# A change to a kernel

A Trainium2 kernel in raw Bass. Each change is traced through the code before it is run; then its result is given, and at the end why.

## The inputs

From the reference program:

~~~python
D_MODEL = 1024
BATCH = 1
SEQ = 1024
DEPTH = 1
GRID_W = 64
CTX_LEN = 256
MLA_HEADS = 8
QK_NOPE = 128
QK_ROPE = 64
V_DIM = 128
Q_LORA = 384
KV_LORA = 256
ROPE_BASE = 10000.0
ROPE_PAIRS = QK_ROPE // 4
Q_BLOCK = 128
ATTN_SCALE = (QK_NOPE + QK_ROPE) ** -0.5
MLA_WIDTH = MLA_HEADS * V_DIM
ML_HEADS = 4
ML_INNER = 1024
ML_HEAD_DIM = ML_INNER // ML_HEADS
QKV_BLOCK = 4
QKV_NBLK = ML_INNER // QKV_BLOCK
CONV_W = 5
CHUNK = 128
N_EXPERTS = 16
EXPERT_FF = 1024
CAP_FACTOR = 2
EPS = 1e-6
IN_SIZES = (Q_LORA, KV_LORA, QK_ROPE, ML_INNER, ML_INNER, D_MODEL, D_MODEL)
IN_DIM = Q_LORA + KV_LORA + QK_ROPE + 2 * ML_INNER + 2 * D_MODEL
DEPTH_2 = 2
D_MIX = D_MODEL
W_F = D_MIX // 4
W_ATT = D_MIX // 4
W_CONV = D_MIX // 4
W_POOL = D_MIX // 4
HEAD_DIM = 64
N_HEADS = W_ATT // HEAD_DIM
N_KV_HEADS = N_HEADS // 2
GQA = N_HEADS // N_KV_HEADS
KV_DIM = N_KV_HEADS * HEAD_DIM
ATT_SCALE = HEAD_DIM ** -0.5
ROPE_FREQS = HEAD_DIM // 4
ROPE_THETA = 10000.0
F_HEADS = 4
def setup_inputs(seed=0):
    out = dict(first_inputs(seed))
    for name, value in second_inputs(seed + 1).items():
        if name != "x":
            out[name + "_2"] = value
    return out
def setup_inputs(seed=0):
    import zlib
    import numpy as np
    out = dict(_drawn_inputs(seed))
    spreads = {}
    factors = {'ctx': 5.923,
     'c_ctx': 4.805,
     'b_mod': 3.984,
     'norm1': 8.0,
     'q_norm': 8.0,
     'w_uq': 4.228,
     'kv_norm': 8.0,
     'conv_b': 8.0,
     'ml_norm': 8.0,
     'ml_skip': 8.0,
     'norm2': 8.0,
     'final_norm': 2.93,
     'ctx_2': 8.0,
     'c_ctx_2': 6.458,
     'b_mod_2': 2.769,
     'q_gain_2': 23.506,
     'k_gain_2': 23.594,
     'conv_b_2': 42.648,
     'pool_scale_2': 10.571}
    for name, (base, spread) in spreads.items():
        noise = np.random.default_rng([zlib.crc32(name.encode()), seed]).standard_normal(out[name].shape)
        drawn = base * np.exp(spread * noise) if base else spread * noise
        out[name] = __import__('jax').numpy.asarray(drawn.astype(out[name].dtype))
    for name, factor in factors.items():
        out[name] = (out[name] * factor).astype(out[name].dtype)
    return out
~~~

## The kernel

This version passes the check below. Parts that the changes do not touch are left out, as marked.

~~~python
from contextlib import ExitStack
import numpy as np
import concourse.bass as bass
from concourse import mybir
F32 = mybir.dt.float32
FR = mybir.dt.float32r
I32 = mybir.dt.int32
U32 = mybir.dt.uint32
ALU = mybir.AluOpType
ACT = mybir.ActivationFunctionType
AX = mybir.AxisListType
ds = bass.ds
P = 128
BANK = 512
D = 1024
KD = D // P
N_LAT, N_CTX = 1024, 256
N_ALL = N_CTX + N_LAT
LT, CT = N_LAT // P, N_CTX // P
# ... lines 20 to 23 left out
HEADS, NOPE, ROPE, VD = 8, 128, 64, 128
# ... lines 25 to 31 left out
N_EXP, FF = 16, 1024
CAP = 2 * N_LAT // N_EXP
FT = FF // P
# ... lines 35 to 39 left out
T_Q, T_K, T_V, T_ZA, T_UF, T_ZF, T_B, T_C, T_H, T_ZC, T_UP, T_ZP = 0, 2, 3, 4, 6, 8, 10, 12, 14, 16, 18, 20
# ... lines 41 to 86 left out
    def sb(self, name, shape, dt=F32):
        return self.enter_context(self.nc.sbuf_tensor(f"{self.tag}_{name}", shape, dt))
    def ps(self, name, shape, dt=F32):
        return self.enter_context(self.nc.psum_tensor(f"{self.tag}_{name}", shape, dt))
    def sem(self, name):
        self.sems.append(self.nc.alloc_semaphore(f"{self.tag}_{name}"))
        return self.sems[-1]
# ... lines 94 to 100 left out
        self.eng, self.sem, self.n, self.base = eng, sem, 0, 0
# ... lines 102 to 105 left out
def accumulate(nc, out, pairs):
    last = len(pairs) - 1
    for n, (lhsT, rhs) in enumerate(pairs):
        mm = nc.tensor.matmul(out, lhsT, rhs, start=n == 0, stop=n == last)
    return mm
# ... lines 111 to 113 left out
    return bass.AP(tensor=ap.tensor, offset=ap.offset, ap=[[0, parts]] + [list(x) for x in ap.ap])
def modulation(nc, g):
    io = g.io
    RING = 6
    MOD_N = 2 * 6 * D
    with Phase(nc, "mod") as ph:
        raw = ph.sb("raw", [P, 2, P])
# ... lines 121 to 125 left out
        tp = ph.ps("tp", [P, 2, BANK])
# ... lines 127 to 130 left out
        w_in = [ph.sem(f"w_in{j}") for j in range(RING)]
# ... lines 132 to 135 left out
        first = [(io["norm1"], 8), (io["q_norm"], 3), (io["kv_norm"], 2), (io["conv_b"], 8), (io["ml_norm"], 8),
                 (io["ml_skip"], 8), (io["conv_w"], 40)]
# ... lines 138 to 227 left out
def normed_transposed(nc, g, tag, segments, norm, mod, at_shift, at_scale, hT, low=None, scratch=None):
    with Phase(nc, tag) as ph:
# ... lines 230 to 237 left out
        SLOTS = 4
        tp = ph.ps("tp", [P, SLOTS, 2, BANK])
# ... lines 240 to 330 left out
    io = g.io
# ... lines 332 to 338 left out
        ps = ph.ps("ps", [P, 2, BANK])
        w_in, cs_in = ph.sem("w_in"), ph.sem("cs_in")
# ... lines 341 to 429 left out
    io = g.io
# ... lines 431 to 447 left out
        high, sum_ready, qp_high, qp_ready = ph.sem("high"), ph.sem("sum_ready"), ph.sem("qp_high"), ph.sem("qp_ready")
# ... lines 449 to 482 left out
                def load(head, j, first):
                    if not first:
                        b, earlier = use(head - 1, PROJ - 1)
                        sp.wait_ge(full[b], earlier + 1)
                    q_cols = io["w_uq"].rearrange("(k p) n -> p k n", p=P)
                    kv_cols = io["w_ukv"].rearrange("(k p) n -> p k n", p=P)
                    sp.dma_start(wq[:, :, 0:QK], q_cols[:, :, ds(head * QK, QK)]).then_inc(wt_in, 16)
                    sp.dma_start(wq[:, :, QK:], q_cols[:, :, ds(head * QK + NOPE, ROPE)]).then_inc(wt_in, 16)
                    sp.dma_start(wkv[:], kv_cols[:, :, ds(head * (NOPE + VD), NOPE + VD)]).then_inc(wt_in, 16)
# ... lines 492 to 553 left out
                def one(head, j, first):
                    project(head, j)
                    if first:
                        for t in range(LAG):
                            scores(head, t, j)
                    for h, t in steps(head, first):
                        scores(head, (t + LAG) % LT, j)
                        pe.wait_ge(p_ready, h * LT + t + 1)
                        turn(h, t, 0)
                        turn(h, t, 1)
                        if first and t == 0:
                            turn(h, t, 2)
                        else:
                            pj = j if h is head and t > 0 else 1 - j
                            turn(h, t, 2, output(before(h, t)[1], pj))
# ... lines 569 to 616 left out
                def one(head, j, first):
                    copy_projections(head, j)
                    if first:
                        exp(head, 0)
                    for h, t in steps(head, first):
                        exp(*after(h, t))
                        copy_turned(h, t, 0)
                        copy_turned(h, t, 1)
                        copy_turned(h, t, 2, None if first and t == 0 else before(h, t))
# ... lines 626 to 672 left out
                def one(head, j, first):
                    split(head, j)
                    if first:
                        maximum(head, 0)
                    for h, t in steps(head, first):
                        maximum(*after(h, t))
                        normalise(h, t)
# ... lines 680 to 685 left out
def credit(eng, sem, n):
    eng.sem_inc(sem, n)
def stream_weights(sp, view, w, w_in, tile_done, segs, width=P):
# ... lines 689 to 709 left out
    io = g.io
# ... lines 711 to 713 left out
        ps = ph.ps("ps", [P, 2, 2, BANK])
        w_in = [ph.sem(f"w_in{j}") for j in range(2)]
# ... lines 716 to 720 left out
                stream_weights(sp, io["w_in"].rearrange("(k p) n -> p k n", p=P), w, w_in, tile_done, segs)
# ... lines 722 to 751 left out
def inner(nc, g):
    io = g.io
    with Phase(nc, "inn") as ph:
        w = ph.sb("w", [P, 2, KD, P])
        cv = ph.sb("cv", [P, 2, W_PAD])
        ps = ph.ps("ps", [P, 2, 3, BANK])
        w_in = [ph.sem(f"w_in{j}") for j in range(2)]
# ... lines 759 to 763 left out
        with nc.Block() as block:
            @block.sync
            def _(sp):
                stream_weights(sp, io["w_in"].rearrange("(k p) n -> p k n", p=P), w, w_in, tile_done, segs)
# ... lines 768 to 802 left out
            def _(dve):
# ... lines 804 to 806 left out
                with dve.Fori(0, KD // 2) as i:
                    for j in range(2):
# ... lines 809 to 811 left out
                        for tp in range(TAPS):
                            src = g.xm[:, ds(t, 1), tp:tp + n_out].rearrange("p o n -> p (o n)")
# ... lines 814 to 821 left out
    io = g.io
# ... lines 823 to 827 left out
        ps = ph.ps("ps", [P, 2, BANK])
# ... lines 829 to 894 left out
def gate_rows(nc, g):
    io = g.io
    with Phase(nc, "gro") as ph:
# ... lines 898 to 907 left out
        tp = ph.ps("tp", [P, 2, BANK])
# ... lines 909 to 915 left out
        with nc.Block() as block:
# ... lines 917 to 962 left out
            def _(dve):
# ... lines 964 to 994 left out
                flat = colp[:].rearrange("p u q r -> p (u q r)")
# ... lines 996 to 1007 left out
def mlstm(nc, g):
    io = g.io
    with Phase(nc, "mls") as ph:
# ... lines 1011 to 1027 left out
        dn = ph.sb("dn", [P, 4, 2])
# ... lines 1029 to 1031 left out
        S, H, U = sb_, hb, ub
# ... lines 1033 to 1061 left out
        with nc.Block() as block:
# ... lines 1063 to 1158 left out
            def _(act):
                act.sem_inc(free[0], 1)
                act.sem_inc(free[1], 1)
                with act.Fori(0, ML_HEADS // 2) as i:
                    for j in range(2):
                        head = 2 * i + j
                        for n, (dst, parts) in enumerate(projections(j)):
                            if n % 2 == 0:
                                act.wait_ge(full[0], head * (PU // 2) + n // 2 + 1)
                                src = U[:, 0, 0, :] if n < 8 else U[:, 0, 0, :].rearrange("p (a n) -> p a n", a=2)
# ... lines 1169 to 1180 left out
            def _(dve):
# ... lines 1182 to 1184 left out
                with dve.Fori(0, ML_HEADS // 2) as i:
# ... lines 1186 to 1188 left out
                    for j in range(2):
                        head = 2 * i + j
                        dve.wait_ge(ld[j], 64 * (i + 1))
                        for n, (dst, parts) in enumerate(projections(j)):
                            if n % 2 == 1:
                                dve.wait_ge(full[1], head * (PU // 2) + n // 2 + 1)
                                src = U[:, 0, 1, :] if n < 8 else U[:, 0, 1, :].rearrange("p (a n) -> p a n", a=2)
                                dve.tensor_copy(dst, src).then_inc(free[1], 1)
                        for u in range(NT):
# ... lines 1198 to 1220 left out
                            if u >= CT:
# ... lines 1222 to 1232 left out
                                for d in range(2):
                                    c = tile_of(u, d) - CT
                                    dst = g.hs[:, c, ds(head * DH, DH)]
                                    first = u - CT < LT // 2
# ... lines 1237 to 1243 left out
def readout(nc, g):
    io = g.io
    with Phase(nc, "rdo") as ph:
# ... lines 1247 to 1252 left out
        tp = ph.ps("tp", [P, 4, BANK])
        ps = ph.ps("ps", [P, 2, 2, BANK])
# ... lines 1255 to 1258 left out
        w_in = [ph.sem(f"w_in{j}") for j in range(2)]
# ... lines 1260 to 1357 left out
def merge(nc, g):
    io = g.io
    with Phase(nc, "mrg") as ph:
# ... lines 1361 to 1365 left out
        h2 = ph.sb("h2", [P, 2, D])
# ... lines 1367 to 1371 left out
        tp = ph.ps("tp", [P, 2, BANK])
        lg = ph.ps("lg", [P, BANK])
        at = ph.ps("at", [P, BANK])
# ... lines 1375 to 1381 left out
        with nc.Block() as block:
# ... lines 1383 to 1396 left out
            def _(pool):
                for n in range(LT):
                    pool.wait_ge(h2_done, n + 1)
                    pool.dma_start(g.x1[n * P:(n + 1) * P, :], x[:, n % 2, :]).then_inc(stored[n % 2], 16)
                    pool.dma_start(g.h2[n * P:(n + 1) * P, :], h2[:, n % 2, :]).then_inc(stored[n % 2], 16)
# ... lines 1402 to 1404 left out
            def _(pe):
# ... lines 1406 to 1412 left out
                def route_tile(n):
# ... lines 1414 to 1422 left out
                    accumulate(nc, lg[:, 0:N_EXP], [(h2T[:, n % 2, k * P:(k + 1) * P], wr[:, k, :])
                                                    for k in range(KD)]).then_inc(logits, 1)
                def turn_aff(n):
                    pe.wait_ge(aff, n + 1)
                    pe.wait_ge(aff_c, n)
                    pe.transpose(at[0:N_EXP, 0:P], pr[:, n % 2, :], g.ident[:]).then_inc(aff_t, 1)
# ... lines 1429 to 1438 left out
            def _(act):
                def probabilities(n):
                    j = n % 2
                    act.wait_ge(nmax, n + 1)
                    act.activation(pr[:, j, :], lg[:, 0:N_EXP], ACT.Exp, bias=st[:, j, 4:5],
                                   accum_out=st[:, j, 5:6]).then_inc(exped, 1)
                for n in range(LT):
# ... lines 1446 to 1452 left out
                    for b in range(2):
                        act.wait_ge(turned, 2 * n + b + 1)
                        act.activation(h2T[:, j, b * BANK:(b + 1) * BANK], tp[:, b, :], ACT.Copy).then_inc(h2t_done, 1)
                probabilities(LT - 1)
            @block.vector
            def _(dve):
# ... lines 1459 to 1461 left out
                def softmax(n):
# ... lines 1463 to 1466 left out
                    step(dve.tensor_reduce(st[:, j, 6:7], lg[:, 0:N_EXP], AX.X, ALU.max))
# ... lines 1468 to 1471 left out
                def copy_aff(n):
                    dve.wait_ge(aff_t, n + 1)
                    dve.tensor_copy(g.affT[:, n * P:(n + 1) * P], at[0:N_EXP, 0:P]).then_inc(aff_c, 1)
                for n in range(LT):
# ... lines 1476 to 1479 left out
                    step(dve.tensor_tensor(h2[:, j, :], acc[:, j].rearrange("p c n -> p (c n)"), g1[:], ALU.mult))
                    dve.wait_ge(x_in[j], 16 * (n // 2 + 1))
                    dve.tensor_tensor(x[:, j, :], x[:, j, :], h2[:, j, :], ALU.add).then_inc(x1_done, 1)
                    dve.wait_ge(squared, n + 1)
                    dve.tensor_scalar(st[:, j, 1:2], st[:, j, 0:1], 1.0 / D, EPS, ALU.mult, ALU.add).then_inc(var_done, 1)
                    dve.wait_ge(root_done, n + 1)
                    step(dve.reciprocal(st[:, j, 3:4], st[:, j, 2:3]))
                    step(dve.scalar_tensor_tensor(h2[:, j, :], x[:, j, :], st[:, j, 3:4], a2[:], ALU.mult, ALU.mult))
                    dve.tensor_tensor(h2[:, j, :], h2[:, j, :], b2[:], ALU.add).then_inc(h2_done, 1)
                    if n:
# ... lines 1490 to 1500 stand in the diff
        val = ph.sb("val", [N_EXP, CAP])
        idx = ph.sb("idx", [N_EXP, CAP], U32)
        idf = ph.sb("idf", [N_EXP, CAP])
        zero = ph.sb("zero", [P, D])
        tp = ph.ps("tp", [P, BANK])
        dve_step, found, turned, cleared, stored = (ph.sem(n) for n in (
            "dve_step", "found", "turned", "cleared", "stored"))
# ... lines 1508 to 1515 stand in the diff
                pool.wait_ge(cleared, 1)
                for n in range(LT):
                    pool.dma_start(g.moe[n * P:(n + 1) * P, :], zero[:]).then_inc(stored, 16)
                pool.wait_ge(stored, 16 * LT)
            @block.vector
            def _(dve):
                step = Steps(dve, dve_step)
                src = g.affT
                for r in range(CAP // 8):
                    cur = g.affT[:, :] if r == 0 else work[:, (r - 1) % 2, :]
                    a = slice(8 * r, 8 * r + 8)
# ... lines 1527 to 1529 left out
                dve.tensor_copy(idf[:], idx[:]).then_inc(found, 1)
                dve.wait_ge(turned, 1)
                step(dve.tensor_copy(g.gval[:], tp[:, 0:N_EXP]))
                step(dve.tensor_copy(g.gidx[:], tp[:, N_EXP:2 * N_EXP]))
            @block.tensor
            def _(pe):
                pe.wait_ge(found, 1)
# ... lines 1537 to 1668 stand in the diff
        g2, fn = ph.sb("g2", [P, D]), ph.sb("fn", [P, D])
        x = ph.sb("x", [P, LT, D])
        y = ph.sb("y", [P, LT, D])
        junk = ph.sb("junk", [P, 2, D])
        st = ph.sb("st", [P, LT, 4])
        loaded = ph.sem("loaded")
        x_in = [ph.sem(f"x_in{n}") for n in range(LT)]
        names = ("x2_done", "squared", "var_done", "root_done", "out_done", "dve_step", "stored")
        x2_done, squared, var_done, root_done, out_done, dve_step, stored = (ph.sem(n) for n in names)
        with nc.Block() as block:
            @block.sync
            def _(sp):
                sp.dma_start(g2[:], spread(g.modrow[0, 5 * D:6 * D])).then_inc(loaded, 16)
                for n in range(LT):
                    sp.dma_start(x[:, n, :], g.x1[n * P:(n + 1) * P, :]).then_inc(x_in[n], 16)
                    sp.dma_start(y[:, n, :], g.moe[n * P:(n + 1) * P, :]).then_inc(x_in[n], 16)
# ... lines 1685 to 1718 left out
def over_tiles(eng, segs, body):
    base = 0
    for col, pairs, chunks in segs:
        for j in range(2):
            body(base + j, j, chunks, col + j * P)
        if pairs > 1:
            with eng.Fori(0, pairs - 1) as i:
# ... lines 1726 to 1729 left out
def parts_of(nc, g, l, last):
    io = g.io
    KH = KD // 2
    with Phase(nc, f"pr{l}") as ph:
        raw = ph.sb("raw", [P, 2, KH, P])
        wh, wl = ph.sb("wh", [P, 2, KH, P], FR), ph.sb("wl", [P, 2, KH, P], FR)
        ps = ph.ps("ps", [P, 2, 3, BANK])
        w_in = [ph.sem(f"w_in{h}") for h in range(2)]
        high, low, used, read_out = (ph.sem(n) for n in ("high", "low", "used", "read_out"))
        segs = [(0, 1, LAT_CHUNKS), (2 * P, 1, ALL_CHUNKS), (4 * P, 9, LAT_CHUNKS)] if last else [(0, 11, ALL_CHUNKS)]
        with nc.Block() as block:
            @block.sync
            def _(sp):
                view = io["w_in_2"][l].rearrange("(h k p) n -> h p k n", p=P, h=2)
                def load(t, j, chunks, col):
                    for h in range(2):
                        wait_count(sp, low, 2 * t + h - 1)
                        sp.dma_start(raw[:, h], view[h][:, :, ds(col, P)]).then_inc(w_in[h], 16)
                over_tiles(sp, segs, load)
            @block.tensor
            def _(pe):
                def multiply(t, j, chunks, col):
                    wait_count(pe, read_out, t - 1)
                    for h in range(2):
                        pe.wait_ge(low, 2 * t + h + 1)
                        for c, (c0, cn) in enumerate(chunks):
                            cols = slice(c0, c0 + cn)
# ... lines 1757 to 1763 left out
                        mm.then_inc(used, 1)
                over_tiles(pe, segs, multiply)
            @block.scalar
            def _(act):
                prev = []
                def read(t, j, chunks):
# ... lines 1770 to 1772 left out
                    act.activation(g.parts[:, ds(t, 1), N_CTX:].rearrange("p o n -> p (o n)"),
                                   ps[:, j, 0:2, :].rearrange("p c n -> p (c n)"), ACT.Copy).then_inc(read_out, 1)
                def step(t, j, chunks, col):
                    for h in range(2):
                        act.wait_ge(w_in[h], 16 * (t + 1))
                        wait_count(act, used, 2 * t + h - 1)
                        act.activation(wh[:, h], raw[:, h], ACT.Copy).then_inc(high, 1)
# ... lines 1780 to 1784 left out
                act.wait_ge(used, 2 * tiles)
                read(tiles - 1, 1, prev[0])
            @block.vector
            def _(dve):
                def step(t, j, chunks, col):
                    for h in range(2):
                        dve.wait_ge(high, 2 * t + h + 1)
                        dve.tensor_tensor(wl[:, h], raw[:, h], wh[:, h].bitcast(F32), ALU.subtract).then_inc(low, 1)
                over_tiles(dve, segs, step)
def queries_keys(nc, g, l, last):
    io = g.io
# ... lines 1796 to 1799 left out
        ps = ph.ps("ps", [P, 2, BANK])
# ... lines 1801 to 1853 left out
def attention_2(nc, g, l, last):
    with Phase(nc, f"at{l}") as ph:
        raw = ph.sb("raw", [P, N_ALL])
# ... lines 1857 to 1868 left out
        scored, maxed, bias_ready, exped, inv_ready, p_ready, raw_in, high, low, z_done, y_done = (
# ... lines 1870 to 1883 left out
        def half(h):
            return slice((h % 2) * HD, (h % 2) * HD + HD)
        with nc.Block() as block:
            @block.sync
            def _(sp):
                for i, (what, h) in enumerate(loads):
                    if i:
                        sp.wait_ge(low, i)
                    for side in range(2):
                        src = g.parts[h * HD:(h + 1) * HD, T_K, :] if what == "k" else \
# ... lines 1894 to 1896 left out
            def _(pe):
# ... lines 1898 to 1910 left out
                def scores(n):
# ... lines 1912 to 1916 left out
                    for c0 in range(0, keys, BANK):
                        cols = slice(c0, min(c0 + BANK, keys))
# ... lines 1919 to 1925 left out
                for n, (h, q0, keys) in enumerate(items):
# ... lines 1927 to 1930 left out
                    for c, (t0, tn) in enumerate(gs):
                        more = n - 1 if c == len(gs) - 1 and n else None
# ... lines 1933 to 2024 left out
def fourier(nc, g, l, name):
    io = g.io
# ... lines 2027 to 2029 left out
    with Phase(nc, f"f{name}{l}") as ph:
# ... lines 2031 to 2037 left out
        flat = bank[:].rearrange("p f s h n -> p (f s h) n")
# ... lines 2039 to 2109 left out
def conv_pool(nc, g, l, streams):
    io = g.io
    CP, PP = 1, 8
    with Phase(nc, f"cp{l}") as ph:
        tc = ph.sb("tc", [P, N_ALL + 3 * CP])
        yc = ph.sb("yc", [P, N_ALL])
        up = ph.sb("up", [P, N_ALL + 3 * PP])
# ... lines 2117 to 2120 left out
        ps = ph.ps("ps", [P, 2, BANK])
        zeroed, loaded, z_done, d_done, y_done, up_ready = (ph.sem(n) for n in (
# ... lines 2123 to 2130 left out
        with nc.Block() as block:
# ... lines 2132 to 2157 left out
            def _(dve):
                step = Steps(dve, dve_step)
                dve.wait_ge(loaded, 16 * (len(streams) + 4))
                for j in range(2):
                    dve.wait_ge(up_ready, j + 1)
                    src, w = up, 1
                    for q in range(2 * j + 2):
# ... lines 2165 to 2172 left out
                        src, w = dst, 2 * w
# ... lines 2174 to 2203 left out
            def _(pe):
                pe.wait_ge(loaded, 16 * (len(streams) + 4))
                for n, (j, (c0, cn)) in enumerate(jobs):
# ... lines 2207 to 2209 left out
                    accumulate(nc, ps[:, n % 2, 0:cn], [(pw[:, j, :], dd[:, j, c0:c0 + cn])]).then_inc(full, 1)
def project_out(nc, g, l, jobs):
    io = g.io
    with Phase(nc, f"po{l}") as ph:
        w = g.wo
        gate = ph.sb("gate", [P, 2, D])
# ... lines 2216 to 2221 left out
        multiplied, y_done, out_done = ph.sem("multiplied"), ph.sem("y_done"), ph.sem("out_done")
        tiles = [(src[t * P:(t + 1) * P, :], dst[t * P:(t + 1) * P, :], s, col + t * P)
                 for src, dst, s, col, n in jobs for t in range(n)]
        with nc.Block() as block:
            @block.sync
            def _(sp):
                for s in range(2):
                    a = (48 + l * 24 + 16) * P
                    sp.dma_start(gate[:, s, :], spread(g.modrow[s, a:a + D])).then_inc(loaded, 16)
                for n, (src, _, _, _) in enumerate(tiles):
                    if n >= 2:
                        sp.wait_ge(out_done, n - 1)
                    sp.dma_start(x[:, n % 2, :], src).then_inc(x_in[n % 2], 16)
# ... lines 2235 to 2242 left out
            def _(pe):
                pe.wait_ge(g.wo_in, 16)
                for n, (_, _, _, col) in enumerate(tiles):
                    if n >= 2:
                        pe.wait_ge(y_done, n - 1)
# ... lines 2248 to 2252 left out
            def _(dve):
                dve.wait_ge(loaded, 32)
                for n, (_, _, s, _) in enumerate(tiles):
# ... lines 2256 to 2259 left out
                    dve.tensor_tensor(y[:, j, :], acc[:, j].rearrange("p c n -> p (c n)"), gate[:, s, :],
                                      ALU.mult).then_inc(y_done, 1)
                    dve.wait_ge(x_in[j], 16 * (n // 2 + 1))
                    dve.wait_ge(y_done, n + 1)
                    dve.tensor_tensor(y[:, j, :], y[:, j, :], x[:, j, :], ALU.add).then_inc(out_done, 1)
def layer(nc, g, l, sb):
    last = l == 1
    x, xc = (g.xb, g.xcb) if last else (g.xa, g.io["ctx_2"])
    streams = [("lat", N_CTX, N_LAT)] if last else [("ctx", 0, N_CTX), ("lat", N_CTX, N_LAT)]
    with ExitStack() as outer:
        g.parts = sb("parts", [P, D_IN2 // P, N_ALL], outer, tag=f"l{l}")
        flat = g.parts[:].rearrange("p t n -> p (t n)")
        with ExitStack() as projecting:
            high, g.hT_low = (sb(n, [P, KD, N_ALL], projecting, dt=FR, tag=f"l{l}") for n in ("h_high", "h_low"))
# ... lines 2274 to 2283 left out
        with Phase(nc, f"wo{l}") as wo:
            g.wo, g.wo_in = flat[:, 0:KD * D].rearrange("p (k n) -> p k n", n=D), wo.sem("wo_in")
# ... lines 2286 to 2292 left out
def program(nc, io, out):
    g = Shared()
    g.io, g.out = io, out
    with ExitStack() as whole:
        def sb(name, shape, stack=whole, dt=F32, tag="g"):
            return stack.enter_context(nc.sbuf_tensor(f"{tag}_{name}", shape, dt))
        def dram(name, shape, dt=F32):
            return nc.dram_tensor("g_" + name, shape, dt).ap()
        g.ident, g.rev, g.ones, g.block64, g.rot = (sb(n, [P, P]) for n in ("ident", "rev", "ones", "block64", "rot"))
# ... lines 2302 to 2314 left out
        g.h2 = dram("h2", [N_LAT, D])
        g.moe = dram("moe", [N_LAT, D])
# ... lines 2317 to 2320 left out
        with ExitStack() as first:
            g.hT = sb("hT", [P, KD, N_ALL], first)
            normed_transposed(nc, g, "n1", [(io["ctx"], CT // 2, 1, 0), (io["x"], LT // 2, 0, N_CTX)],
                              g.pa[:, PA_NORM1:PA_NORM1 + KD], g.mod1, 0, KD, g.hT)
            with ExitStack() as att:
                g.ql = sb("ql", [P, QL, N_LAT], att)
                g.kl = sb("kl", [P, KL, N_ALL], att)
                g.kpe_hi = sb("kpe_hi", [P, N_ALL], att, FR)
                g.kpe_lo = sb("kpe_lo", [ROPE, N_ALL], att, FR)
# ... lines 2330 to 2335 left out
            with ExitStack() as ml:
                g.gts = sb("gts", [P, NT, 16], ml)
                g.cols = sb("cols", [P, NT, 6, 4, 2], ml)
# ... lines 2339 to 2347 left out
                gate_rows(nc, g)
            g.hs = sb("hs", [P, LT, D], first)
            mlstm(nc, g)
            readout(nc, g)
        with ExitStack() as moe:
            g.affT = sb("affT", [N_EXP, N_LAT], moe)
            g.gval = sb("gval", [P, N_EXP], moe)
# ... lines 2355 to 2362 stand in the diff
        for l in range(2):
            layer(nc, g, l, sb)
_IN = ["x", "c", "ctx", "c_ctx", "w_mod", "b_mod", "norm1", "w_in", "q_norm", "w_uq", "kv_norm", "w_ukv", "conv_w",
       "conv_b", "w_qblk", "w_kblk", "w_vblk", "w_gate", "b_gate", "ml_norm", "ml_skip", "w_out", "norm2", "w_router",
       "w_e_gate", "w_e_up", "w_e_down", "final_norm", "c_2", "ctx_2", "c_ctx_2", "w_mod_2", "b_mod_2", "norm_g_2",
       "w_in_2", "q_gain_2", "k_gain_2", "w_fourier_2", "conv_w_2", "conv_b_2", "pool_w_2", "pool_scale_2", "w_out_2"]
_FLAT = {"c", "b_mod", "norm1", "q_norm", "kv_norm", "conv_w", "conv_b", "b_gate", "ml_norm", "ml_skip", "norm2",
         "c_2", "b_mod_2", "norm_g_2", "conv_w_2", "conv_b_2", "pool_scale_2"}
_DROP = {"x", "ctx", "w_mod", "w_in", "w_uq", "w_ukv", "w_qblk", "w_kblk", "w_vblk", "w_gate", "w_out", "w_router",
         "w_e_gate", "w_e_up", "w_e_down", "ctx_2"}
# ... lines 2373 to 2376 left out
    arrays, io = {}, {}
    def give(name, a):
        arrays[f"in_{name}"] = a
        io[name] = nc.dram_tensor(f"in_{name}", a.shape, mybir.dt.from_np(a.dtype), kind="ExternalInput").ap()
# ... lines 2381 to 2389 left out
~~~

## The check

Each version is built for the chip and then run in the instruction-level simulator with its race detector on. The run must end, and the outputs must be finite and agree with the reference within bounds. A version can fail by a data race, a semaphore race, a deadlock, NaN or inf, wrong values, a read of memory that it has not written, or a refusal by the build. The simulator fills memory that was never written with NaN and refuses most reads of bytes that still belong to an earlier tile. The race detector takes semaphore waits and drains, with what follows from them, as order. Queue order serves between TensorE's matmuls and transposes, except in the row-tile case below; on another engine it does not order a compute instruction's write after an earlier compute instruction's read, whatever the distance. It also counts as data races, when nothing orders them, two engines on one PSUM bank and 32-partition quadrant, reads included; two matmuls from different row tiles of one tiling mode into one bank and quadrant; and two Pool instructions in which different Q7 cores both read or both write the same 16 partitions, the cores being counted from each operand's start partition. A wait on an engine's compute instruction covers its earlier compute instructions. Most reads of SBUF or PSUM bytes last written under another tensor's name are refused, padding included.

## Change 1, to the kernel above

~~~diff
--- before.py
+++ after.py
@@ -1490,11 +1490,18 @@
                         softmax(n - 1)
                 softmax(LT - 1)
                 copy_aff(LT - 1)
-def expert_weights(sp, g, e, s):
-    src = g.io[("w_e_gate", "w_e_up")[s % 2] if s < 4 else "w_e_down"].rearrange("e (k p) n -> e p k n", p=P)
-    half = s // 2 if s < 4 else s - 4
-    sp.dma_start(g.we[:, s:s + 1], src[ds(e, 1), :, :, half * BANK:(half + 1) * BANK]
-                 .rearrange("e p k n -> p e k n")).then_inc(g.we_in[s], 16)
+RING = 4
+UNITS = 12 * N_EXP
+POOL_SLOT = RING - 1
+def gate_at(e):
+    return 12 * e - 4 if e else 0
+def up_at(e):
+    return 12 * e + 4
+def down_at(e):
+    return 12 * e + 12 if e < N_EXP - 1 else UNITS - 4
+def expert_unit(sp, g, name, e, u, m):
+    src = g.io[name][e].rearrange("(u k p) n -> u p k n", p=P, k=2)
+    sp.dma_start(g.raw[:, m % RING], src[u]).then_inc(g.raw_in[m % RING], 16)
 def route(nc, g):
     with Phase(nc, "rte") as ph:
         work = ph.sb("work", [N_EXP, 2, N_LAT])
@@ -1508,8 +1515,8 @@
         with nc.Block() as block:
             @block.sync
             def _(sp):
-                for s in range(6):
-                    expert_weights(sp, g, 0, s)
+                for u in range(RING):
+                    expert_unit(sp, g, "w_e_gate", 0, u, u)
             @block.gpsimd
             def _(pool):
                 pool.memset(zero[:], 0.0).then_inc(cleared, 1)
@@ -1537,132 +1544,231 @@
                 pe.transpose(tp[:, 0:N_EXP], val[:], g.ident[0:N_EXP, 0:N_EXP])
                 pe.transpose(tp[:, N_EXP:2 * N_EXP], idf[:], g.ident[0:N_EXP, 0:N_EXP]).then_inc(turned, 1)
 def experts(nc, g):
-    io = g.io
     with Phase(nc, "exp") as ph:
-        w, w_in = g.we, g.we_in
+        raw, raw_in = g.raw, g.raw_in
+        wh, wl = ph.sb("wh", [P, RING, 2, D], FR), ph.sb("wl", [P, RING, 2, D], FR)
         ix = ph.sb("ix", [P, 2], U32)
-        xs = ph.sb("xs", [P, D])
-        xsT = ph.sb("xsT", [P, D])
+        xs = ph.sb("xs", [P, 2, D])
+        xh, xl = ph.sb("xh", [P, 2, D], FR), ph.sb("xl", [P, 2, D], FR)
         act_a = ph.sb("act_a", [P, FF])
         hid = ph.sb("hid", [P, FF])
-        hidT = ph.sb("hidT", [P, FF])
-        y = ph.sb("y", [P, D])
-        gu = ph.ps("gu", [P, 4, BANK])
-        tp = ph.ps("tp", [P, 2, BANK])
-        dn = ph.ps("dn", [P, 2, BANK])
-        used = [ph.sem(f"used{s}") for s in range(6)]
-        names = ("ix_ready", "gathered", "x_turned", "xt_done", "silu_done", "hid_done", "h_turned", "ht_done",
-                 "y_done", "scattered")
-        to_ready, may_go, y_free = ph.sem("to_ready"), ph.sem("may_go"), ph.sem("y_free")
-        ix_ready, gathered, x_turned, xt_done, silu_done, hid_done, h_turned, ht_done, y_done, scattered = (
-            ph.sem(n) for n in names)
+        hh, hl = ph.sb("hh", [P, FF], FR), ph.sb("hl", [P, FF], FR)
+        y = ph.sb("y", [P, 2, D])
+        gate_ps, up_ps, tp, dn = (ph.ps(n, [P, 2, BANK]) for n in ("gate", "up", "tp", "dn"))
+        flat = lambda ps: ps[:].rearrange("p b n -> p (b n)")
+        names = ("ix_ready", "gathered0", "gathered1", "x_turned", "x_high", "x_low", "silu_done", "hid_done", "h_turned",
+                 "h_high", "h_low", "y_done", "scattered", "to_ready", "high", "low", "low_pool", "used")
+        (ix_ready, gathered0, gathered1, x_turned, x_high, x_low, silu_done, hid_done, h_turned, h_high, h_low, y_done,
+         scattered, to_ready, high, low, low_pool, used) = (ph.sem(n) for n in names)
+        gathered = (gathered0, gathered1)
+        def low_of(m):
+            return (low_pool, m // RING + 1) if m % RING == POOL_SLOT else (low, 3 * (m // RING) + m % RING + 1)
         with nc.Block() as block:
             @block.sync
             def _(sp):
-                with sp.Fori(0, N_EXP - 1) as e:
-                    for s in range(6):
-                        sp.wait_ge(used[s], e + 2)
-                        expert_weights(sp, g, e + 1, s)
+                def load(name, e, u, m):
+                    if m >= RING:
+                        sp.wait_ge(*low_of(m - RING))
+                        expert_unit(sp, g, name, e, u, m)
+                for u in range(4):
+                    load("w_e_gate", 0, u, gate_at(0) + u)
+                for u in range(4):
+                    load("w_e_up", 0, u, up_at(0) + u)
+                for e in range(N_EXP):
+                    if e + 1 < N_EXP:
+                        for u in range(4):
+                            load("w_e_gate", e + 1, u, gate_at(e + 1) + u)
+                    for u in range(4):
+                        load("w_e_down", e, u, down_at(e) + u)
+                    if e + 1 < N_EXP:
+                        for u in range(4):
+                            load("w_e_up", e + 1, u, up_at(e + 1) + u)
             @block.gpsimd
             def _(pool):
                 def gather(e):
-                    if not isinstance(e, int):
-                        pool.wait_ge(x_turned, 2 * e)
-                    if isinstance(e, int):
-                        pool.tensor_copy(ix[:, 0:1], g.gidx[:, e:e + 1]).then_inc(ix_ready, 1)
-                    else:
-                        pool.tensor_copy(ix[:, 0:1], g.gidx[:, ds(e, 1)]).then_inc(ix_ready, 1)
+                    if e >= 2:
+                        pool.wait_ge(x_turned, e - 1)
+                    pool.tensor_copy(ix[:, 0:1], g.gidx[:, e:e + 1]).then_inc(ix_ready, 1)
                     pool.wait_ge(ix_ready, e + 1)
-                    pool.sem_inc(may_go, 1)
-                    pool.indirect_dma_start(xs[:], None, g.h2, bass.IndirectOffsetOnAxis(ix[:, 0:1], 0)
-                                            ).then_inc(gathered, 16)
+                    pool.indirect_dma_start(xs[:, e % 2, :], None, g.h2, bass.IndirectOffsetOnAxis(ix[:, 0:1], 0)
+                                            ).then_inc(gathered[e % 2], 16)
                 def scatter(e):
-                    pool.tensor_copy(ix[:, 1:2], g.gidx[:, ds(e, 1)] if not isinstance(e, int) else g.gidx[:, e:e + 1]
-                                     ).then_inc(to_ready, 1)
+                    pool.tensor_copy(ix[:, 1:2], g.gidx[:, e:e + 1]).then_inc(to_ready, 1)
                     pool.wait_ge(to_ready, e + 1)
-                    pool.wait_ge(y_done, e + 2)
-                    pool.sem_inc(may_go, 1)
-                    pool.indirect_dma_start(g.moe, bass.IndirectOffsetOnAxis(ix[:, 1:2], 0), y[:], None,
+                    pool.wait_ge(y_done, e + 1)
+                    if e:
+                        pool.wait_ge(scattered, 16 * e)
+                    pool.indirect_dma_start(g.moe, bass.IndirectOffsetOnAxis(ix[:, 1:2], 0), y[:, e % 2, :], None,
                                             compute_op=ALU.add).then_inc(scattered, 16)
-                    pool.wait_ge(scattered, 16 * (e + 1))
-                    pool.sem_inc(y_free, 1)
-                pool.sem_inc(y_free, 1)
+                def low_part(m):
+                    pool.wait_ge(high, m + 1)
+                    pool.tensor_tensor(wl[:, POOL_SLOT], raw[:, POOL_SLOT], wh[:, POOL_SLOT].bitcast(F32),
+                                       ALU.subtract).then_inc(low_pool, 1)
                 gather(0)
-                with pool.Fori(0, N_EXP - 1) as e:
-                    gather(e + 1)
+                gather(1)
+                low_part(3)
+                gather(2)
+                low_part(7)
+                gather(3)
+                for e in range(N_EXP - 1):
+                    low_part(gate_at(e + 1) + 3)
+                    low_part(down_at(e) + 3)
+                    low_part(up_at(e + 1) + 3)
                     scatter(e)
+                    if e + 4 < N_EXP:
+                        gather(e + 4)
+                low_part(UNITS - 1)
                 scatter(N_EXP - 1)
+                pool.wait_ge(scattered, 16 * N_EXP)
             @block.tensor
             def _(pe):
-                for s in range(6):
-                    credit(pe, used[s], 1)
+                def unit(m, u, out, src_high, src_low):
+                    pe.wait_ge(*low_of(m))
+                    for k in range(2):
+                        at = slice((2 * u + k) * P, (2 * u + k + 1) * P)
+                        first, last = u == 0 and k == 0, u == 3 and k == 1
+                        for half in range(2):
+                            cols = slice(half * BANK, (half + 1) * BANK)
+                            nc.tensor.matmul(out[:, half, :], src_high[:, at], wh[:, m % RING, k, cols], start=first, stop=False)
+                            nc.tensor.matmul(out[:, half, :], src_low[:, at], wh[:, m % RING, k, cols], start=False, stop=False)
+                            mm = nc.tensor.matmul(out[:, half, :], src_high[:, at], wl[:, m % RING, k, cols], start=False,
+                                                  stop=last)
+                    mm.then_inc(used, 1)
                 def turn_x(e):
-                    pe.wait_ge(gathered, 16 * (e + 1))
-                    for b in range(2):
-                        for k in range(4):
-                            mm = pe.transpose(tp[:, b, k * P:(k + 1) * P], xs[:, (4 * b + k) * P:(4 * b + k + 1) * P],
-                                              g.ident[:])
-                        mm.then_inc(x_turned, 1)
-                def one(e, more):
-                    pe.wait_ge(xt_done, 2 * e + 2)
-                    pe.wait_ge(hid_done, 2 * e + 1)
-                    for s in range(4):
-                        pe.wait_ge(w_in[s], 16 * (e + 1))
-                        accumulate(nc, gu[:, s, :], [(xsT[:, k * P:(k + 1) * P], w[:, s, k, :])
-                                                     for k in range(KD)]).then_inc(used[s], 1)
-                    pe.wait_ge(hid_done, 2 * e + 3)
-                    for b in range(2):
-                        for k in range(4):
-                            mm = pe.transpose(tp[:, b, k * P:(k + 1) * P], hid[:, (4 * b + k) * P:(4 * b + k + 1) * P],
-                                              g.ident[:])
-                        mm.then_inc(h_turned, 1)
-                    pe.wait_ge(ht_done, 2 * e + 2)
-                    if more:
-                        turn_x(e + 1)
-                    pe.wait_ge(y_done, e + 1)
-                    for b in range(2):
-                        s = 4 + b
-                        pe.wait_ge(w_in[s], 16 * (e + 1))
-                        accumulate(nc, dn[:, b, :], [(hidT[:, k * P:(k + 1) * P], w[:, s, k, :])
-                                                     for k in range(FT)]).then_inc(used[s], 1)
+                    pe.wait_ge(gathered[e % 2], 16 * (e // 2 + 1))
+                    if e == 1:
+                        pe.wait_ge(x_low, 1)
+                    if e >= 2:
+                        pe.wait_ge(h_low, e - 1)
+                    for k in range(KD):
+                        mm = pe.transpose(tp[:, k // 4, (k % 4) * P:(k % 4 + 1) * P], xs[:, e % 2, k * P:(k + 1) * P],
+                                          g.ident[:])
+                    mm.then_inc(x_turned, 1)
+                def turn_hid(e):
+                    pe.wait_ge(hid_done, e + 1)
+                    pe.wait_ge(x_low, min(e + 2, N_EXP))
+                    for k in range(FT):
+                        mm = pe.transpose(tp[:, k // 4, (k % 4) * P:(k % 4 + 1) * P], hid[:, k * P:(k + 1) * P], g.ident[:])
+                    mm.then_inc(h_turned, 1)
+                def gate(e, u):
+                    if u == 0:
+                        pe.wait_ge(x_low, e + 1)
+                        if e:
+                            pe.wait_ge(silu_done, e)
+                    unit(gate_at(e) + u, u, gate_ps, xh[:, e % 2], xl[:, e % 2])
+                def up(e, u):
+                    if u == 0 and e:
+                        pe.wait_ge(hid_done, e)
+                    unit(up_at(e) + u, u, up_ps, xh[:, e % 2], xl[:, e % 2])
+                def down(e, u):
+                    if u == 0:
+                        pe.wait_ge(h_low, e + 1)
+                        if e:
+                            pe.wait_ge(y_done, e)
+                    unit(down_at(e) + u, u, dn, hh, hl)
                 turn_x(0)
-                with pe.Fori(0, N_EXP - 1) as e:
-                    one(e, True)
-                one(N_EXP - 1, False)
+                turn_x(1)
+                for u in range(4):
+                    gate(0, u)
+                for u in range(4):
+                    up(0, u)
+                for e in range(N_EXP - 1):
+                    gate(e + 1, 0)
+                    gate(e + 1, 1)
+                    turn_hid(e)
+                    gate(e + 1, 2)
+                    gate(e + 1, 3)
+                    for u in range(4):
+                        down(e, u)
+                    up(e + 1, 0)
+                    up(e + 1, 1)
+                    if e + 2 < N_EXP:
+                        turn_x(e + 2)
+                    up(e + 1, 2)
+                    up(e + 1, 3)
+                turn_hid(N_EXP - 1)
+                for u in range(4):
+                    down(N_EXP - 1, u)
             @block.scalar
             def _(act):
-                def copy_x(e):
-                    for b in range(2):
-                        act.wait_ge(x_turned, 2 * e + b + 1)
-                        act.activation(xsT[:, b * BANK:(b + 1) * BANK], tp[:, b, :], ACT.Copy).then_inc(xt_done, 1)
-                def one(e, more):
-                    for half in range(2):
-                        act.wait_ge(used[2 * half], e + 2)
-                        act.activation(act_a[:, half * BANK:(half + 1) * BANK], gu[:, 2 * half, :],
-                                       ACT.Silu).then_inc(silu_done, 1)
-                    for b in range(2):
-                        act.wait_ge(h_turned, 2 * e + b + 1)
-                        act.activation(hidT[:, b * BANK:(b + 1) * BANK], tp[:, b, :], ACT.Copy).then_inc(ht_done, 1)
-                    if more:
-                        copy_x(e + 1)
-                copy_x(0)
-                with act.Fori(0, N_EXP - 1) as e:
-                    one(e, True)
-                one(N_EXP - 1, False)
+                def high_part(m):
+                    act.wait_ge(raw_in[m % RING], 16 * (m // RING + 1))
+                    if m >= RING:
+                        act.wait_ge(used, m - RING + 1)
+                    act.activation(wh[:, m % RING], raw[:, m % RING], ACT.Copy).then_inc(high, 1)
+                def high_x(e):
+                    act.wait_ge(x_turned, e + 1)
+                    act.activation(xh[:, e % 2], flat(tp), ACT.Copy).then_inc(x_high, 1)
+                def high_hid(e):
+                    act.wait_ge(h_turned, e + 1)
+                    act.activation(hh[:], flat(tp), ACT.Copy).then_inc(h_high, 1)
+                def silu(e):
+                    act.wait_ge(used, gate_at(e) + 4)
+                    if e:
+                        act.wait_ge(hid_done, e)
+                    act.activation(act_a[:], flat(gate_ps), ACT.Silu).then_inc(silu_done, 1)
+                for m in range(4):
+                    high_part(m)
+                high_x(0)
+                high_x(1)
+                for m in range(4, 8):
+                    high_part(m)
+                silu(0)
+                for e in range(N_EXP):
+                    first = gate_at(e + 1) if e + 1 < N_EXP else UNITS - 4
+                    for n in range(12 if e + 1 < N_EXP else 4):
+                        high_part(first + n)
+                        if n == 1 and 2 <= e + 1 < N_EXP:
+                            high_x(e + 1)
+                        if n == 5:
+                            high_hid(e)
+                        if n == 7:
+                            silu(e + 1)
+                high_hid(N_EXP - 1)
             @block.vector
             def _(dve):
-                dve.sem_inc(hid_done, 1)
-                dve.sem_inc(y_done, 1)
-                with dve.Fori(0, N_EXP) as e:
-                    for half in range(2):
-                        dve.wait_ge(silu_done, 2 * e + half + 1)
-                        dve.wait_ge(used[2 * half + 1], e + 2)
-                        dve.tensor_tensor(hid[:, half * BANK:(half + 1) * BANK], act_a[:, half * BANK:(half + 1) * BANK],
-                                          gu[:, 2 * half + 1, :], ALU.mult).then_inc(hid_done, 1)
-                    dve.wait_ge(used[5], e + 2)
-                    dve.wait_ge(y_free, e + 1)
-                    dve.tensor_scalar(y[:], dn[:].rearrange("p b n -> p (b n)"), g.gval[:, ds(e, 1)], None,
-                                      ALU.mult).then_inc(y_done, 1)
+                def low_part(m):
+                    if m % RING != POOL_SLOT:
+                        dve.wait_ge(high, m + 1)
+                        dve.tensor_tensor(wl[:, m % RING], raw[:, m % RING], wh[:, m % RING].bitcast(F32),
+                                          ALU.subtract).then_inc(low, 1)
+                def low_x(e):
+                    dve.wait_ge(x_high, e + 1)
+                    dve.tensor_tensor(xl[:, e % 2], flat(tp), xh[:, e % 2].bitcast(F32), ALU.subtract).then_inc(x_low, 1)
+                def low_hid(e):
+                    dve.wait_ge(h_high, e + 1)
+                    dve.tensor_tensor(hl[:], flat(tp), hh[:].bitcast(F32), ALU.subtract).then_inc(h_low, 1)
+                def hidden(e):
+                    dve.wait_ge(silu_done, e + 1)
+                    dve.wait_ge(used, up_at(e) + 4)
+                    if e:
+                        dve.wait_ge(h_turned, e)
+                    dve.tensor_tensor(hid[:], act_a[:], flat(up_ps), ALU.mult).then_inc(hid_done, 1)
+                def weighted(e):
+                    dve.wait_ge(used, down_at(e) + 4)
+                    if e >= 2:
+                        dve.wait_ge(scattered, 16 * (e - 1))
+                    dve.tensor_scalar(y[:, e % 2, :], flat(dn), g.gval[:, e:e + 1], None, ALU.mult).then_inc(y_done, 1)
+                for m in range(4):
+                    low_part(m)
+                low_x(0)
+                low_x(1)
+                for m in range(4, 8):
+                    low_part(m)
+                for e in range(N_EXP):
+                    first = gate_at(e + 1) if e + 1 < N_EXP else UNITS - 4
+                    for n in range(12 if e + 1 < N_EXP else 4):
+                        low_part(first + n)
+                        if n == 1 and 2 <= e + 1 < N_EXP:
+                            low_x(e + 1)
+                        if n == 2:
+                            hidden(e)
+                        if n == 5:
+                            low_hid(e)
+                        if n == 10:
+                            weighted(e)
+                low_hid(N_EXP - 1)
+                weighted(N_EXP - 1)
 def moe_out(nc, g):
     io = g.io
     with Phase(nc, "fin") as ph:
@@ -2355,8 +2461,8 @@
             g.gidx = sb("gidx", [P, N_EXP], moe, U32)
             merge(nc, g)
             with Phase(nc, "wts") as wts:
-                g.we = wts.sb("we", [P, 6, KD, BANK])
-                g.we_in = [wts.sem(f"we_in{s}") for s in range(6)]
+                g.raw = wts.sb("raw", [P, RING, 2, D])
+                g.raw_in = [wts.sem(f"raw_in{s}") for s in range(RING)]
                 route(nc, g)
                 experts(nc, g)
         moe_out(nc, g)
~~~

### Trace

1. The diff, in its order.
 - `expert_weights` gives way to `RING`, `UNITS`, `gate_at`, `up_at`, `down_at` and `expert_unit`, which loads [128, 2, 1024] weight units into `g.raw[:, m % 4]` and signals `g.raw_in[m % 4]`.
 - `route`: SP preloads units 0 to 3.
 - `experts` buffers: `wh`/`wl` rings, doubled `xs`, `xh`, `xl` and `y`, single `hh`/`hl`, four PSUM tensors of two banks each, and new semaphores. `ix` keeps its two columns.
 - SP: unrolled loads. Pool: gathers run ahead, and `low_part` is added. PE: three-product matmuls. ACT: high parts and silu. DVE: low parts, `hidden`, `weighted`.
 - `program`: `g.we` becomes `g.raw`.

2. Unit numbering. gate(0) is 0–3, up(0) 4–7, gate(1) 8–11, down(0) 12–15, up(1) 16–19, gate(2) 20–23. At the end, gate(15) is 176–179, down(14) 180–183, up(15) 184–187 and down(15) 188–191. PE issues in this order, so `used` equals the unit count. Every unit appears once.

3. Does the ring reuse a slot early? Load m waits `low_of(m - RING)`. That low part waited `high >= m-3`, so both readers of `raw` are done. `high_part(m)` waits `used >= m-3`, so PE has finished unit m-4, which itself waited for its low part. This protects `wh` and `wl`. The counts agree: unit 6 needs `low` 3*1+2+1 = 6 (units 0, 1, 2, 4, 5, 6), and unit 7 needs `low_pool` 2. Pool takes 3, 7, 11, 15, 19, …, 187, 191 in order. Each `raw_in` has one DMA in flight, because the next load follows a low part that lies behind the earlier wait.

4. PSUM: 4 × 2 banks = 8. For `tp`, `turn_x(1)` waits `x_low` 1, `turn_hid(0)` waits `x_low` 2, and `turn_x(2)` waits `h_low` 1. ACT reads `tp` first and DVE follows through `x_high` or `h_high`, so the readers never overlap. `gate_ps` is guarded by `silu_done`, `up_ps` by `hid_done` and `dn` by `y_done`. Each half accumulates in its own bank with one start per group, and the transposes landing between units use `tp` only. Each DVE instruction has at most one PSUM input.

5. Is `xh[:, 0]` overwritten while up(0) reads it? `high_x(2)` waits `x_turned` 3, and `turn_x(2)` stands after up(0) on PE, which completes in order. `hh`: `high_hid(1)` waits `h_turned` 2, after down(0). `hid` is held by `h_turned`, and `act_a` by `hid_done`. `y[:, 0]` at e=2 waits `scattered` 16. All of these hold.

6. Could the engines block each other? First trip: PE runs units 8 and 9, then `turn_hid(0)` needs `hid_done` 1. DVE reaches `hidden(0)` after low 10, whose high part needs `used` 7, and that stands. `high_hid(0)` follows high 13, needing `used` 10, reached with unit 9 before `turn_hid`. `silu(1)` follows high 15, needing 12 units, which are done before down(0). `weighted(0)` follows low 18 (`used` 15) and needs 16. Middle: `high_x(2)` follows high 21 (`used` 18), and `turn_x(2)` stands after unit 17. Pool does low 19, `scatter(0)`, then `gather(4)` on `x_turned` 3, before low 23. No cycle. Last: high 191 needs `used` 188, complete before `turn_hid(15)`; `x_low` is capped at 16 there.

7. Space per partition: `raw` 32 KiB, `wh` and `wl` 64, `xs` 8, `xh` and `xl` 16, `act_a` and `hid` 8, `hh` and `hl` 8, `y` 8, about 144 KiB against roughly 124 before. The total with resident globals cannot be formed here, and the growth is moderate. The FR subtraction on Pool has only SBUF operands, and the same subtraction into FR already stands on DVE.

8. Now the waits that left Pool. The old `gather(e + 1)` began with `pool.wait_ge(x_turned, 2 * e)` on a shifted index, which proved the preceding gather complete. The new one has `if e >= 2: pool.wait_ge(x_turned, e - 1)`, which proves only gather e-2. Yet every gather uses the same column: `pool.tensor_copy(ix[:, 0:1], ...)`, followed by an indirect DMA whose offsets are `ix[:, 0:1]`.

9. By hand: `gather(0)` copies, waits `ix_ready` 1 and issues the DMA into `xs[:, 0, :]`. `gather(1)` has no wait before its copy, so it rewrites `ix[:, 0:1]` with nothing showing that DMA 0 has read its offsets. Is the read finished at issue? The Trainium skill has SWDGE descriptors computed by a pair of Q7 cores, and says that a Pool core may start the next instruction while others are still in the previous one. So cores 2 to 7 may overwrite partitions 16–127 before the generating cores have used them. The check also refuses queue order for a write after an earlier read. `wait_ge(ix_ready, 2)` comes after the copy and cannot help.

10. Does a later trip escape? `gather(2)` waits `x_turned` 1, which covers DMA 0, while DMA 1 reads the same column. The same holds for `gather(3)` against DMA 2.

11. The scatter column: `scatter(1)` copies into `ix[:, 1:2]` first, and only afterwards runs `pool.wait_ge(scattered, 16 * e)`. The old code waited on `scattered` at the end of each scatter. Between the two scatters Pool waits on `x_turned` and `high`. Neither carries scatter 0's completion at e=0, since `weighted(1)` does not wait on `scattered`. So the write to column 1 is likewise unordered with scatter 0's offset read.

12. The other semaphores: `gathered0` takes its second DMA only after `x_turned` 1, and scatters are serialised on `scattered`, so no increments mix. Accumulating scatters never overlap in `g.moe`.

13. Weighing: rings, PSUM handoffs and the schedule close. The fault is the single offset column rewritten under an outstanding indirect DMA, first met at `gather(1)` on every schedule and again at `scatter(1)`. Wrong rows could follow, but the detector should report first. A data race on `ix` is forecast; the doubt is whether the offset read is treated as finished when the DMA is issued.

Verdict before the run: it fails with a data race (chance of passing: 27 in 100).

### Result

The version failed with a data race.

~~~text
RaceCondition: Single-core race (core 0)
WRITE(exp_ix) without proper synchronization with prior op READ(exp_ix) that updates exp_gathered0 to 16, but this WRITE only waited on exp_gathered0 >= 0 since its last clear or decrement (293 increments before that are not counted).
Prior Instruction I-9517 :  PL DMACopy out=[dt.float32@exp_xs_set:[[2048, 128], [1, 1024]]] in=[dt.float32@g_h2_set:[[1024, 1024], [1, 1024]], dt.uint32@exp_ix_set:[[2, 128], [1, 1]], R[Pool_last_index_9515]] queue=qPoolDynamic mode=Copy oob_is_err=True cce_op=AluOpType.bypass single_packet=False ant_dge_precooked=False  update:S[exp_gathered0]+=16
Current Instruction I-9518 :  PL TensorCopy out=[dt.uint32@exp_ix_set:[[2, 128], [1, 1]]] in=[dt.uint32@g_gidx_set+1:[[16, 128], [1, 1]]]  update:S[exp_ix_ready]++1
~~~

## Trying a fix

Step 9 found this: I-9518 is the copy in `gather(1)`, rewriting `ix[:, 0:1]` while I-9517, the first gather, reads `exp_ix` with only `exp_gathered0` >= 0 waited. Steps 10 and 11 add later gathers and scatters. Offsets must outlive each DMA; private columns supply that and keep gathers ahead.

~~~diff
--- before.py
+++ after.py
@@ -1548,5 +1548,5 @@
         raw, raw_in = g.raw, g.raw_in
         wh, wl = ph.sb("wh", [P, RING, 2, D], FR), ph.sb("wl", [P, RING, 2, D], FR)
-        ix = ph.sb("ix", [P, 2], U32)
+        ix = ph.sb("ix", [P, 2 * N_EXP], U32)
         xs = ph.sb("xs", [P, 2, D])
         xh, xl = ph.sb("xh", [P, 2, D], FR), ph.sb("xl", [P, 2, D], FR)
@@ -1589,15 +1589,15 @@
                     if e >= 2:
                         pool.wait_ge(x_turned, e - 1)
-                    pool.tensor_copy(ix[:, 0:1], g.gidx[:, e:e + 1]).then_inc(ix_ready, 1)
+                    pool.tensor_copy(ix[:, e:e + 1], g.gidx[:, e:e + 1]).then_inc(ix_ready, 1)
                     pool.wait_ge(ix_ready, e + 1)
-                    pool.indirect_dma_start(xs[:, e % 2, :], None, g.h2, bass.IndirectOffsetOnAxis(ix[:, 0:1], 0)
+                    pool.indirect_dma_start(xs[:, e % 2, :], None, g.h2, bass.IndirectOffsetOnAxis(ix[:, e:e + 1], 0)
                                             ).then_inc(gathered[e % 2], 16)
                 def scatter(e):
-                    pool.tensor_copy(ix[:, 1:2], g.gidx[:, e:e + 1]).then_inc(to_ready, 1)
+                    pool.tensor_copy(ix[:, N_EXP + e:N_EXP + e + 1], g.gidx[:, e:e + 1]).then_inc(to_ready, 1)
                     pool.wait_ge(to_ready, e + 1)
                     pool.wait_ge(y_done, e + 1)
                     if e:
                         pool.wait_ge(scattered, 16 * e)
-                    pool.indirect_dma_start(g.moe, bass.IndirectOffsetOnAxis(ix[:, 1:2], 0), y[:, e % 2, :], None,
+                    pool.indirect_dma_start(g.moe, bass.IndirectOffsetOnAxis(ix[:, N_EXP + e:N_EXP + e + 1], 0), y[:, e % 2, :], None,
                                             compute_op=ALU.add).then_inc(scattered, 16)
                 def low_part(m):
~~~

Each of the 32 columns is written once, and its DMA is issued only after `ix_ready` or `to_ready` counts that copy, so no write follows an offset read. The tensor grows from 8 to 128 bytes per partition, a small risk against an unknown space total. No wait or count changes, so the order of the engines stands. What remains is a later fault that the first stop hid, in the split products or the left-out lines. Chance of passing: 86 in 100.

The patched version passed the check.

The run confirms that the five edited lines clear the race on `ix`, and that no further fault stops the check; the patched version was not run on a chip. It cures the fault: the offsets have 32 columns, none reused, and no wait is added, so gathers still run ahead. It gives up 120 bytes per partition. The gather and scatter edits were not tested apart: the failing run's message shows the race only for the gather's column, so the need for the scatter edit rests on the code.

## Why change 1 failed

The deciding rule is the check's: on Pool, queue order does not order a write after an earlier read. An indirect DMA's offsets are such a read, so rewriting them needs a wait that follows the DMA's completion, or an explicit drain on Pool. Before the change `pool.wait_ge(x_turned, 2 * e)`, through PE's wait on `gathered`, gave that to the gathers, and `pool.wait_ge(scattered, 16 * (e + 1))` gave it to the scatters.

The trace in hindsight. Steps 8 and 9 decided it, and step 10 holds. Two figures are wrong, and neither bears on the verdict. Step 9 gives cores 2 to 7 partitions 16–127, but with 16 partitions per core they own 32–127. Step 7's "roughly 124 before" is 120 KiB: 96 for `we` and 4 for each of `xs`, `xsT`, `act_a`, `hid`, `hidT` and `y`.

Step 9's account of cores overwriting offsets before they are used is inference. The run does not settle when the offsets are read, and whether a chip would take wrong rows is unclear. Step 11's scatter race was not reported, since the first race stopped the run; the patched version has neither. Its pass also supports, in the simulator, the ring, PSUM and schedule counts of steps 2 to 6, and the space left open in step 7.

To carry over. When gathers or scatters are made to run ahead, count the buffers that hold their offsets as well as their data: offset bytes that are rewritten need a wait that follows the completion of the indirect DMA that last read those bytes, or an explicit drain on Pool.
